# A change to a kernel

A Trainium2 kernel in Tile. Each change is traced through the code before it is run; then its result is given, and at the end why.

## The inputs

From the reference program:

~~~python
D_MODEL = 1024
BATCH = 1
SEQ = 256
DEPTH = 1
HEAD_DIM = 64
N_MOBA_HEADS = 6
N_DIL_HEADS = 6
N_MEM_HEADS = 4
N_MEM = 256
MOBA_BLOCK = 256
MOBA_TOPK = 3
MOBA_QCHUNK = 128
DIL_PATTERNS = ((128, 1), (512, 4), (2048, 16))
DIL_BLOCK = 128
D_FF = 2816
CONV_WIDTH = 3
ROPE_THETA = 10000.0
EPS = 1e-6
N_BRANCHES = 3
MOBA_W = N_MOBA_HEADS * HEAD_DIM
DIL_W = N_DIL_HEADS * HEAD_DIM
MEM_W = N_MEM_HEADS * HEAD_DIM
IN_COLS = 3 * MOBA_W + 3 * DIL_W + MEM_W + N_BRANCHES * D_MODEL
DEPTH_2 = 2
CHUNK = 64
Q_BLOCK = 128
LN_EPS = 1e-5
DEEPNORM_ALPHA = (2 * DEPTH_2) ** 0.25
DEEPNORM_BETA = (8 * DEPTH_2) ** -0.25
FFN_RES = 0.5
H_A = 8
HD_A = 64
ROT_A = HD_A // 4
ROPE_THETA_2 = 500000.0
A_W = H_A * 2 * HD_A
H_B = 16
P_B = 64
D_INNER = H_B * P_B
G_B = 2
N_B = 128
CONV_B = 4
CONV_DIM = D_INNER + 2 * G_B * N_B
H_C = 16
HD_C = 64
C_W = H_C * HD_C
N_BRANCH = 3
BR_W = 1024
_SEGMENTS = (A_W, A_W, A_W, D_INNER, CONV_DIM, H_B, C_W, C_W, C_W, N_BRANCH * D_MODEL)
def setup_inputs(seed=0):
    out = dict(first_inputs(seed))
    for name, value in second_inputs(seed + 1).items():
        if name != "x":
            out[name + "_2"] = value
    return out
def setup_inputs(seed=0):
    import zlib
    import numpy as np
    out = dict(_drawn_inputs(seed))
    spreads = {}
    factors = {'mix_norm_g': 8.0,
     'mem_norm_g': 8.0,
     'moba_q_norm_g': 8.0,
     'moba_k_norm_g': 8.0,
     'dil_q_norm_g': 8.0,
     'dil_k_norm_g': 8.0,
     'mem_q_norm_g': 8.0,
     'mem_k_norm_g': 8.0,
     'ffn_norm_g': 3.871,
     'ffn_conv_b': 7.688,
     'gate_bias_2': 8.0,
     'diff_lambda_2': 6.242,
     'diff_subln_g_2': 33.284,
     'ssm_conv_b_2': 8.0,
     'ssm_A_log_2': 27.856,
     'ssm_D_2': 29.426,
     'ssm_norm_g_2': 26.473}
    for name, (base, spread) in spreads.items():
        noise = np.random.default_rng([zlib.crc32(name.encode()), seed]).standard_normal(out[name].shape)
        drawn = base * np.exp(spread * noise) if base else spread * noise
        out[name] = jnp.asarray(drawn.astype(out[name].dtype))
    for name, factor in factors.items():
        out[name] = (out[name] * factor).astype(out[name].dtype)
    return out
~~~

## The kernel

This version passes the check below. Parts that the changes do not touch are left out, as marked.

~~~python
import math
from collections import deque
import numpy as np
import concourse.bass as bass
import concourse.tile as tile
from concourse import mybir
F32 = mybir.dt.float32
F32R = mybir.dt.float32r
BF16 = mybir.dt.bfloat16
I32 = mybir.dt.int32
AF = mybir.ActivationFunctionType
ALU = mybir.AluOpType
AX = mybir.AxisListType
S = 256
D = 1024
KD = 8
NFF = 22
FF = 2816
BIG = -1.0e30
ALPHA = 4.0 ** 0.25
N_UNITS = 642
NB = 8
NRAW = 4
NSLAB = 16
LAG = 1
TAIL = 6
EXTRA = 4
SLACK = 1000.0
MORE = 4000.0
LOW = 4
DMA_SCRATCH = 1024
def lam_init(layer):
    return 0.8 - 0.6 * math.exp(-0.3 * layer)
def _consts():
    i = np.arange(128)[:, None]
    j = np.arange(128)[None, :]
    c64 = np.arange(64)[None, :]
    same = (i // 64) == (j // 64)
    f = np.float32
    cf = np.concatenate([
        (i == j).astype(f),
        -(i >= j).astype(f),
        -np.ones((128, 128), f),
        (same & (i <= j)).astype(f),
        same.astype(f),
        (same & (i % 64 == 63)).astype(f),
        np.broadcast_to(i == 63, (128, 128)).astype(f),
        np.broadcast_to(i == 127, (128, 128)).astype(f),
        (i % 64 == c64).astype(f),
        (c64 >= i % 64).astype(f),
    ], axis=1)
    t = np.concatenate([i + 0 * j, (i + 128) + 0 * j, (i + 128) + 0 * j], axis=1)
    s = np.concatenate([j + 0 * i, j + 0 * i, (j + 128) + 0 * i], axis=1)
    dist = t - s
    mult = ((dist >= 0) & (dist <= 128)).astype(f) + ((dist >= 0) & (dist % 4 == 0)) + ((dist >= 0) & (dist % 16 == 0))
    mult = mult.astype(f)
    masks = np.concatenate([
        np.where(j > i, f(BIG), f(0)),
        np.where(i >= j, f(BIG), f(0)),
        np.where(i < 64, f(BIG), f(0)) + 0 * c64.astype(f),
        np.where(mult == 0, f(BIG), f(0)),
        mult,
    ], axis=1).astype(f)
    return np.ascontiguousarray(cf), np.ascontiguousarray(masks)
def _rot_tables():
    inv = (500000.0 ** (-(np.arange(8, dtype=np.float32) * np.float32(2.0) / np.float32(16.0)).astype(np.float64))).astype(np.float32)
    ang = (np.arange(S, dtype=np.float32)[:, None] * inv[None, :]).astype(np.float32)
    return np.cos(ang.astype(np.float64)).astype(np.float32), np.sin(ang.astype(np.float64)).astype(np.float32)
def _inv_freq():
    return (10000.0 ** (-(np.arange(32, dtype=np.float32) / np.float32(32.0)).astype(np.float64))).astype(np.float32)
class Slots:
    def __init__(self, items):
        self.free = deque(items)
    def get(self):
        return self.free.popleft()
    def put(self, *xs):
        for x in xs:
            self.free.append(x)
    def __len__(self):
        return len(self.free)
class Rot:
    def __init__(self, items):
        self.items = items
        self.i = 0
    def __call__(self):
        x = self.items[self.i % len(self.items)]
        self.i += 1
        return x
class Clock:
    COST = {"act": (100.0, 0.83), "dve": (75.0, 1.04), "pool": (250.0, 1.7)}
    def __init__(self):
        self.t = {"pe": 0.0, "act": 0.0, "dve": 0.0, "pool": 0.0, "dma": 0.0}
        self.wrote = {}
        self.read = {}
        self.mark = 0.0
    def blocks(self, ap):
        dims = list(ap.ap)
        lo = ap.offset % dims[0][0] if dims[0][0] else ap.offset
        hi = lo + sum(st * (n - 1) for st, n in dims[1:])
        return [(ap.name, i) for i in range(lo // 128, hi // 128 + 1)]
    def op(self, eng, cost, outs, ins, wait=0.0, tail=0.0):
        t = max(self.t[eng], wait)
        for ap in ins:
            for k in self.blocks(ap):
# ... lines 105 to 120 left out
    def __init__(self, eng, name, clock):
        self.eng, self.name, self.clock = eng, name, clock
# ... lines 123 to 148 left out
    def __init__(self, nc, clock):
        self.tensor = nc.tensor
        self.scalar = Engine(nc.scalar, "act", clock)
        self.vector = Engine(nc.vector, "dve", clock)
        self.gpsimd = Engine(nc.gpsimd, "pool", clock)
        self.sync = Engine(nc.sync, "dma", clock)
class Side:
    def __init__(self, clock, width=4):
        self.wait = deque()
        self.live = []
        self.width = width
        self.clock = clock
    def add(self, g):
        self.wait.append([max(self.clock.t["act"], self.clock.t["dve"]) + 190.0, g])
    def fill(self):
        while len(self.live) < self.width and self.wait:
            self.live.append(self.wait.popleft())
    def advance(self, e):
        c = self.clock
        c.mark = 0.0
        try:
            got = next(e[1])
        except StopIteration:
            self.live.remove(e)
            return True
        e[0] = c.t["pe"] + 500.0 if got is None else max(got, c.mark + 190.0)
        return got is not None
    def tick(self):
        self.fill()
        for e in list(self.live):
            if e[0] <= self.clock.t["pe"] and self.advance(e):
                return
    def force(self):
        self.fill()
        for e in sorted(self.live, key=lambda e: e[0]):
            if self.advance(e):
                return True
        return False
    def drain(self):
        while self.live or self.wait:
            assert self.force(), "side work cannot advance"
class Builder:
    def __init__(self, tc, aps, pools, upto=None):
        self.tc, self.a = tc, aps
        self.clock = Clock()
        self.nc = Chip(tc.nc, self.clock)
        self.sb, self.ps = pools
        self.desc = []
        self.upto = upto
        self.side = Side(self.clock)
        self.alloc()
    def t(self, name, shape, dt=F32):
        return self.sb.tile(shape, dt, name=name)
    def shared(self, place, shape, dt):
        self.n_shared += 1
        x = self.sb.tile(shape, dt, name=f"{place}_{self.n_shared}", tag=place)
        self.place[x.name] = place
        return x
    def alloc(self):
        t = self.t
        self.n_shared = 0
        self.place = {}
        self.banks = Slots([self.ps.tile([128, 512], F32, name=f"bank{i}") for i in range(8)])
        self.raw = [t(f"raw{i}", [128, 1024]) for i in range(NRAW)]
        self.wslot = Slots([(t(f"wh{i}", [128, 1024], F32R), t(f"wl{i}", [128, 1024], F32R)) for i in range(NB)])
        self.units = {}
        self.lent = {}
        self.hold = False
        self.retire = False
        self.rel = deque()
        self.refs = {}
        self.n_dma = self.n_split = self.n_take = 0
        self.X = t("X", [128, 2, 1024])
        self.XH = t("XH", [128, KD, S], F32R)
        self.XL = t("XL", [128, KD, S], F32R)
        self.osl = Slots([self.shared(f"o{i}", [128, KD, S], F32R) for i in range(4)])
        self.slab = Slots([self.shared(f"slab{i}", [128, 1024], F32) for i in range(NSLAB)])
        self.t1 = Rot([t(f"ta{i}", [128, 256]) for i in range(5)])
        self.t2 = Rot([t(f"tb{i}", [128, 512]) for i in range(2)])
        self.ws = Slots([t(f"ws{i}", [128, 64]) for i in range(4)])
        self.cf = t("cf", [128, 1152])
        c = self.cf
        self.ident = c[:, 0:128]
        self.tneg = c[:, 128:256]
        self.oneg = c[:, 256:384]
        self.ctri = c[:, 384:512]
        self.csame = c[:, 512:640]
        self.cend = c[:, 640:768]
        self.clast = [c[:, 768:896], c[:, 896:1024]]
        self.i64 = c[:, 1024:1088]
        self.tri64 = c[:, 1088:1152]
        self.bf = t("bf", [128, 832], BF16)
        b = self.bf
        self.identb = b[:, 0:128]
        self.mcaus = b[:, 128:256]
        self.mstick = b[:, 256:384]
        self.mdiff = b[:, 384:448]
        self.mdil = b[:, 448:832]
        self.pf = t("pf", [128, 490])
        p = self.pf
# ... lines 249 to 265 left out
    def flag(self, key):
        self.ready1[key] = max(self.clock.t["act"], self.clock.t["dve"]) + 190.0
    def after(self, *keys):
        while any(k not in self.ready1 for k in keys):
            yield None
        t = max(self.ready1[k] for k in keys)
        if t > self.clock.t["pe"]:
            yield t
    def slab1(self):
        while not len(self.slab):
            assert self.side.force(), "no slab"
        return self.slab.get()
    def slabs(self, n):
        return [self.slab1() for _ in range(n)]
    def timed(self, f, *args):
        self.clock.mark = 0.0
        f(*args)
        return self.clock.mark + 190.0
    def need(self, banks=0, slabs=0):
        while len(self.banks) < banks + 3 or len(self.slab) < slabs:
            yield None
    def borrow(self, n):
        self.retire = False
        for _ in range(n):
            u = tuple(self.shared(self.place[x.name], [128, 1024], F32R) for x in self.slabs(2))
            self.lent[id(u)] = u
            self.wslot.put(u)
    def unborrow(self):
        self.retire = True
        for _ in range(len(self.wslot)):
            self.wput(self.wslot.get())
    def wput(self, u):
        if self.retire and id(u) in self.lent:
            self.slab.put(*(self.shared(self.place[x.name], [128, 1024], F32) for x in self.lent.pop(id(u))))
        else:
            self.wslot.put(u)
    def _dma_to(self, n):
        while self.n_dma < min(n, N_UNITS):
            self.nc.sync.dma_start(out=self.raw[self.n_dma % NRAW], in_=self.a["wall"][self.n_dma])
            self.n_dma += 1
    def pump(self, lag=LAG, need=0):
        nc, c = self.nc, self.clock
        while len(self.rel) > lag:
            self.wput(self.rel.popleft())
        while self.n_split < N_UNITS and len(self.wslot):
            self._dma_to(self.n_split + 1)
            raw = self.raw[self.n_split % NRAW]
            if self.n_split >= need:
                now = c.t["pe"] + (MORE if self.n_split - self.n_take < LOW else 0.0)
                if c.wrote[raw.name, 0][0] > now or max(c.t["act"], c.t["dve"]) > now + SLACK:
                    break
            u = self.wslot.get()
            wh, wl = u
            nc.scalar.copy(out=wh, in_=raw)
# ... lines 320 to 323 left out
    def take(self, *d):
        n = self.n_take + 1
        if self.n_split < n:
            self.pump(LAG, n)
        if self.n_split < n:
            self.pump(0, n)
        self.desc.append(d)
        u = self.units.pop(self.n_take)
        self.n_take += 1
        return u
    def done(self, u):
        self.rel.append(u)
    def mm(self, out, lhsT, rhs, **kw):
        n = 1
        for d in rhs.shape[1:]:
            n *= d
        self.nc.tensor.matmul(out, lhsT, rhs, **kw)
        slow = rhs.dtype == F32 or (rhs.dtype == F32R and n < 256)
        self.clock.op("pe", n * (4 if slow else 1) / 2.4, [out], [lhsT, rhs], 0.0, 60.0)
    def tr(self, out, in_):
        self.nc.tensor.transpose(out, in_, self.ident)
        self.clock.op("pe", 54.0, [out], [in_], 0.0, 60.0)
    def mm3(self, out, lh, ll, rh, rl, start, stop):
        self.mm(out, lh, rh, start=start, stop=False)
        self.mm(out, lh, rl, start=False, stop=False)
        self.mm(out, ll, rh, start=False, stop=stop)
        if not self.hold:
            self.pump()
        self.side.tick()
    def rstd(self, ss, n, scale, eps):
        v = self.st()[:, 0:n]
        r = self.st()[:, 0:n]
        self.nc.vector.tensor_scalar(out=v, in0=ss, scalar1=scale, scalar2=eps, op0=ALU.mult, op1=ALU.add)
        self.nc.gpsimd.tensor_tensor(out=r, in0=v, in1=self.mhalf[:, 0:n], op=ALU.pow)
        return r
    def split(self, src, h, l, scale=None):
        nc = self.nc
        if scale is None:
            nc.scalar.copy(out=h, in_=src)
            nc.vector.tensor_tensor(out=l, in0=src, in1=h.bitcast(F32), op=ALU.subtract)
        else:
            nc.scalar.activation(h, src, AF.Copy, scale=scale)
            nc.vector.scalar_tensor_tensor(out=l, in0=src, scalar=scale, in1=h.bitcast(F32), op0=ALU.mult, op1=ALU.subtract)
    def to_T(self, src, half, H, L):
        for c in range(2):
            b = self.banks.get()
            bv = b.rearrange("p (k t) -> p k t", k=4)
            for k in range(4):
                self.tr(bv[:, k, :], src[:, (4 * c + k) * 128:(4 * c + k + 1) * 128])
            o = (slice(None), slice(4 * c, 4 * c + 4), slice(half * 128, half * 128 + 128))
            self.split(bv, H[o], L[o])
            self.banks.put(b)
    def proj_a(self, H, L, evac, *d):
        us = [self.take("a", *d, q) for q in range(4)]
        for half in range(2):
# ... lines 379 to 387 left out
            self.banks.put(bank)
    def mm_b(self, out, u, H, L, tok=slice(0, S)):
        wh, wl = u
        for k in range(KD):
            c = slice(k * 128, k * 128 + 128)
            self.mm3(out, wh[:, c], wl[:, c], H[:, k, tok], L[:, k, tok], k == 0, k == KD - 1)
    def pair_b(self, ds, H, L):
        b = self.banks.get()
        bv = b.rearrange("p (c t) -> p c t", c=2)
        for ct in range(2):
            u = self.take("b", *ds[ct])
            self.mm_b(bv[:, ct, :], u, H, L)
            self.done(u)
        return b, bv
    def lead_a(self, ds, mid, evac, H=None, L=None, more=None):
        H = self.XH if H is None else H
        L = self.XL if L is None else L
# ... lines 405 to 428 left out
    def __init__(self, B):
        self.B = B
        self.out = None
        self.emitted = set()
    def emit(self, half):
        if half not in self.emitted:
            self.emitted.add(half)
            self.tr(half)
class Mid(Epilogue):
    def __init__(self, B, x, g, H, L, half=1):
        super().__init__(B)
        self.x, self.g, self.H, self.L = x, g, H, L
    def tok(self):
        def f():
            self.y = self.B.rms_tok(self.x, self.g)
        self.ready = self.B.timed(f)
    def tr(self, half):
        self.B.to_T(self.y, half, self.H, self.L)
        self.B.slab.put(self.y)
class KOuter:
    def __init__(self, B, n, name, tail, epi):
        self.B, self.n, self.name, self.epi = B, n, name, epi
        self.q = {}
        self.next = 0
        self.first_tail = n - tail
        self.u = {}
        self.acc = None
    def unit(self, i):
        if i not in self.u:
            self.u[i] = self.B.take("k", *self.name, i)
        return self.u[i]
    def put(self, i, h, l):
        self.q[i] = (h, l)
    def mms(self, i, half, g):
        B = self.B
        if self.acc is None:
            self.acc = [[B.banks.get() for _ in range(2)] for _ in range(2)]
        wh, wl = self.unit(i)
        h, l = self.q[i]
        hs = slice(half * 128, half * 128 + 128)
        c = slice(g * 512, g * 512 + 512)
        B.mm3(self.acc[half][g], h[:, hs], l[:, hs], wh[:, c], wl[:, c], i == 0, i == self.n - 1)
    def run(self, upto):
        while self.next < min(upto, self.first_tail):
            i = self.next
            for half in range(2):
                for g in range(2):
                    self.mms(i, half, g)
            self.B.done(self.u[i])
            self.next += 1
    def finish(self):
        B = self.B
# ... lines 481 to 491 left out
        def tr0():
            self.epi.tr(0)
            B.hold = False
# ... lines 495 to 507 left out
    def __init__(self, B, gname, alpha=ALPHA, out=None):
        super().__init__(B)
        self.alpha, self.out = alpha, out
        self.gb = B.slabs(2)
        for i in range(2):
            B.nc.sync.dma_start(out=self.gb[i], in_=B.a[gname][i])
# ... lines 514 to 532 left out
    def tr(self, half):
        if self.out is None:
            self.B.to_T(self.B.X[:, half, :], half, self.B.XH, self.B.XL)
class RmsEpi(Epilogue):
    def __init__(self, B, gname):
        super().__init__(B)
        self.y = [None, None]
        self.g = None
        if gname is not None:
            self.g = B.slab1()
            B.nc.sync.dma_start(out=self.g, in_=B.a[gname])
    def tok(self, half, acc):
        B, nc = self.B, self.B.nc
        x = B.X[:, half, :]
        if acc is not None:
            for c in range(2):
                cs = slice(c * 512, c * 512 + 512)
                nc.vector.tensor_tensor(out=x[:, cs], in0=x[:, cs], in1=acc[c], op=ALU.add)
        if self.g is None:
            return
        self.y[half] = B.rms_tok(x, self.g)
        if half == 1:
            B.slab.put(self.g)
    def tr(self, half):
        B = self.B
        src = B.X[:, half, :] if self.g is None else self.y[half]
        B.to_T(src, half, B.XH, B.XL)
        if self.g is not None:
            B.slab.put(self.y[half])
class Kernel(Builder):
    def rms_tok(self, x, g):
        nc = self.nc
        y = self.slab1()
        ss = self.st()
        nc.scalar.activation(y, x, AF.Square, accum_out=ss[:, 0:1])
        r = self.rstd(ss[:, 0:1], 1, 1.0 / D, 1e-6)
        nc.vector.scalar_tensor_tensor(out=y, in0=x, scalar=r, in1=g, op0=ALU.mult, op1=ALU.mult)
        return y
    def prologue(self):
        nc, a = self.nc, self.a
        ld = nc.sync.dma_start
        memt = self.slabs(2)
        gm, gx, pt = self.slabs(3)
        mk = self.slabs(2)
        self.cmul = mk[1]
        self.pt = pt
        self.ready1 = {}
        pos = self.t("pos", [128, 2], I32)
        ld(out=memt[0], in_=a["mem"][0])
        ld(out=gm, in_=a["g_mem"])
        ld(out=self.ident, in_=a["cf"][:, 0:128])
        self._dma_to(2)
        ld(out=memt[1], in_=a["mem"][1])
        self._dma_to(NRAW)
        ld(out=self.X[:, 0, :], in_=a["x"][0])
        ld(out=gx, in_=a["g_mix"])
        nc.gpsimd.memset(self.mhalf, -0.5)
        MH, ML = self.osl.get(), self.osl.get()
        ys = [self.rms_tok(memt[0], gm)]
# ... lines 592 to 596 left out
        self.pump(LAG, 4)
        ld(out=self.X[:, 1, :], in_=a["x"][1])
        ld(out=self.pf, in_=a["pf"])
        ld(out=pos, in_=a["pos"])
        ld(out=pt[:, 0:928], in_=a["pt"])
        m0 = Mid(self, self.X[:, 0, :], gx, self.XH, self.XL, 0)
        m0.tok()
        self.xmid = Mid(self, self.X[:, 1, :], gx, self.XH, self.XL)
        def x_steps():
            m0.tr(0)
            self.flag("x0")
            yield 0
            self.xmid.tok()
            yield 0
        self.lead_a([("memkv", 0)], mid, evac, MH, ML, x_steps)
        self.slab.put(*memt, gm, gx)
        self.osl.put(MH, ML)
        self.side.add(self.mem_qk(None, sl, self.pt[:, 320:384], self.msl[0][:, 0:512], 1.0, "mk"))
        ld(out=self.cf[:, 128:1152], in_=a["cf"][:, 128:1152])
        ld(out=mk[0][:, 0:704], in_=a["masks"][:, 0:704])
        ld(out=self.cmul[:, 0:384], in_=a["masks"][:, 704:1088])
        self.side.add(self.setup(pos, mk[0]))
    def setup(self, pos, masks):
        nc, pt = self.nc, self.pt
        tmp = self.slab1()
        nc.vector.tensor_copy(out=self.identb, in_=self.ident)
        nc.vector.tensor_copy(out=self.bf[:, 128:832], in_=masks[:, 0:704])
        yield 0
        self.slab.put(masks)
        yield from self.rope_tables(pos, tmp)
        for l in range(2):
            b = self.gbias[l]
            nc.vector.tensor_scalar(out=b, in0=b, scalar1=0.5, scalar2=None, op0=ALU.mult)
            nc.vector.tensor_scalar(out=self.subg[l], in0=self.subg[l], scalar1=1.0 - lam_init(l), scalar2=None, op0=ALU.mult)
            lv = pt[:, 384 + 256 * l:640 + 256 * l].rearrange("p (i j d) -> p i j d", i=2, j=2)
            pr = tmp[:, 512:640].rearrange("p (i d) -> p i d", i=2)
            sm = tmp[:, 640:644]
            nc.vector.tensor_tensor(out=pr, in0=lv[:, :, 0, :], in1=lv[:, :, 1, :], op=ALU.mult)
            nc.vector.tensor_reduce(out=sm[:, 0:2], in_=pr, axis=AX.X, op=ALU.add)
            nc.scalar.activation(sm[:, 2:4], sm[:, 0:2], AF.Exp)
            nc.vector.scalar_tensor_tensor(out=self.lam[:, l:l + 1], in0=sm[:, 3:4], scalar=-lam_init(l), in1=sm[:, 2:3], op0=ALU.add, op1=ALU.subtract)
            yield 0
        self.slab.put(tmp)
        self.flag("setup")
    def qk_norm(self, src, n, scale, eps):
        nc = self.nc
        sq = self.t2()[:, 0:n * 64]
        nc.scalar.activation(sq, src, AF.Square)
        ss = self.st()
        nc.vector.tensor_reduce(out=ss[:, 0:n], in_=sq.rearrange("p (h d) -> p h d", d=64), axis=AX.X, op=ALU.add)
        return self.rstd(ss[:, 0:n], n, scale, eps)
    def mem_qk(self, src, slab, gain, out, scale, key):
        nc = self.nc
        y = slab[:, 0:512].rearrange("p (h c) -> p h c", h=2)
        for half in range(2):
            r = self.rsm[key][half]
            y3 = y[:, half, :].rearrange("p (h d) -> p h d", d=64)
            nc.vector.tensor_tensor(out=y3, in0=y3, in1=r[:, :, None].to_broadcast([128, 4, 64]), op=ALU.mult)
            nc.vector.tensor_tensor(out=y3, in0=y3, in1=gain[:, None, :].to_broadcast([128, 4, 64]), op=ALU.mult)
        yield 0
        yield from self.need(1)
        b = self.banks.get()
        bv = b.rearrange("p (k h t) -> p k h t", k=2, h=2)
        for half in range(2):
            for k in range(2):
                self.tr(bv[:, k, half, :], y[:, half, k * 128:k * 128 + 128])
        nc.scalar.activation(out, b, AF.Copy, scale=scale)
        self.banks.put(b)
        self.slab.put(slab)
        self.flag(key)
    def mem_evac(self, key, slab, half, src):
        nc = self.nc
        nc.vector.tensor_copy(out=slab[:, half * 256:half * 256 + 256], in_=src)
        r = self.qk_norm(src, 4, 1.0 / 64, 1e-6)
        keep = self.t(f"rm_{key}_{half}", [128, 4])
        nc.vector.tensor_copy(out=keep, in_=r)
        self.rsm.setdefault(key, []).append(keep)
    def mem_kv(self):
        v = lambda x: x.rearrange("p (h c) -> p h c", h=2)
        self.rsm = {}
        self.msl = self.slabs(2)
        self.mkt, self.mv, self.mqt = v(self.msl[0][:, 0:512]), v(self.msl[0][:, 512:1024]), v(self.msl[1][:, 0:512])
        sl = self.slab1()
        def evac(half, g, bank):
            self.nc.scalar.copy(out=self.mv[:, half, :], in_=bank[:, 256:512])
            self.mem_evac("mk", sl, half, bank[:, 0:256])
            self.banks.put(bank)
        return sl, evac
    def rope_tables(self, pos, tmp):
        nc = self.nc
        pt = self.pt
        TS = lambda o, i, s1, o1, s2=None, o2=None: nc.vector.tensor_scalar(out=o, in0=i, scalar1=s1, scalar2=s2, op0=o1, **({"op1": o2} if o2 is not None else {}))
        ang, k, nh, sn, cs = (tmp[:, 64 * i:64 * i + 64] for i in range(5))
        pf = tmp[:, 320:322]
        nc.vector.tensor_copy(out=pf, in_=pos)
        for h in range(2):
            TS(ang[:, 32 * h:32 * h + 32], pt[:, 896:928], pf[:, h:h + 1], ALU.mult)
        M1 = 1.5 * 2.0 ** 23
        M2 = 1.5 * 2.0 ** 34
        TS(k, ang, float(np.float32(1.0 / (2 * math.pi))), ALU.mult)
        TS(k, k, M1, ALU.add)
        TS(k, k, M1, ALU.subtract)
        TS(nh, k, M2, ALU.add)
        TS(nh, nh, M2, ALU.subtract)
        nc.vector.tensor_tensor(out=k, in0=k, in1=nh, op=ALU.subtract)
        yield 0
        two_pi = 2 * math.pi
        parts = []
        for bits in (5, 16, 27):
            c = math.floor(two_pi * 2.0 ** bits) / 2.0 ** bits
            parts.append(c)
            two_pi -= c
        parts.append(float(np.float32(two_pi)))
        for c in parts:
            for n in (nh, k):
                nc.vector.scalar_tensor_tensor(out=ang, in0=n, scalar=-c, in1=ang, op0=ALU.mult, op1=ALU.add)
            yield 0
        lim = 3.1415925
        TS(ang, ang, lim, ALU.min, -lim, ALU.max)
        nc.scalar.activation(sn, ang, AF.Sin)
        nc.scalar.activation(k, ang, AF.Abs)
        TS(k, k, -1.0, ALU.mult, math.pi / 2, ALU.add)
        nc.scalar.activation(cs, k, AF.Sin)
        yield 0
        self.tab = self.slab1()
        tv = self.tab.rearrange("p (h w s d) -> p h w s d", h=2, w=2, s=4)
        g = pt[:, 0:256].rearrange("p (s d) -> p s d", s=4)
        for h in range(2):
            cb = cs[:, None, 32 * h:32 * h + 32].to_broadcast([128, 4, 32])
            sb = sn[:, None, 32 * h:32 * h + 32].to_broadcast([128, 4, 32])
            nc.vector.tensor_tensor(out=tv[:, h, 0, :, 0:32], in0=g[:, :, 0:32], in1=cb, op=ALU.mult)
            nc.vector.tensor_tensor(out=tv[:, h, 0, :, 32:64], in0=g[:, :, 32:64], in1=cb, op=ALU.mult)
            nc.vector.scalar_tensor_tensor(out=tv[:, h, 1, :, 0:32], in0=g[:, :, 32:64], scalar=-1.0, in1=sb, op0=ALU.mult, op1=ALU.mult)
            nc.vector.tensor_tensor(out=tv[:, h, 1, :, 32:64], in0=g[:, :, 0:32], in1=sb, op=ALU.mult)
            for s in (0, 2):
                TS(tv[:, h, :, s, :], tv[:, h, :, s, :], 0.125, ALU.mult)
            yield 0
# ... lines 734 to 761 left out
        mm = self.mm
# ... lines 763 to 765 left out
        wk = self.slab.get()
        ws = self.ws.get()
        rows = [slice(64 * h, 64 * h + 64) for h in range(2)]
# ... lines 769 to 810 left out
        ov = o[:, 0:256].rearrange("p (q h d) -> p q h d", q=2, h=2)
# ... lines 812 to 822 left out
    def post1(self, g, sl, qk):
# ... lines 824 to 826 left out
        for half in range(2):
# ... lines 828 to 833 left out
            A = tv[:, half, 0, :, None, :]
# ... lines 835 to 854 left out
    def block1(self):
# ... lines 856 to 859 left out
        V = room[0:2]
        Vv = [v.rearrange("p (h c) -> p h c", h=2) for v in V]
        mqs = self.slab1()
        def evac_v(half, i, bank):
            if i == 0:
                nc.scalar.copy(out=Vv[0][:, half, :], in_=bank)
            else:
                nc.scalar.copy(out=Vv[1][:, half, 0:256], in_=bank[:, 0:256])
                self.mem_evac("mq", mqs, half, bank[:, 256:512])
            self.banks.put(bank)
# ... lines 870 to 884 left out
            def evac(half, bank, g=g, sl=sl):
                nc.vector.tensor_copy(out=sl[:, half * 512:half * 512 + 512], in_=bank)
                r = self.qk_norm(bank, 8, 1.0 / 64, 1e-6)
                keep = self.t(f"r1_{g}_{half}", [128, 8])
                nc.vector.tensor_copy(out=keep, in_=r)
                self.rs1[g][half] = keep
# ... lines 891 to 912 left out
        def part(j):
            self.split(ms[j], mh[:, j, :], ml[:, j, :], 0.5)
            ko.put(j, mh[:, j, :], ml[:, j, :])
# ... lines 916 to 1018 left out
    def mixer(self, l, mid, epi):
        nc = self.nc
        T = nc.vector.tensor_tensor
        STT = nc.vector.scalar_tensor_tensor
        side = self.side
        self.ready1 = {}
        tl = lambda sl, i: sl[i // 4].rearrange("p (k t) -> p k t", k=4)[:, i % 4, :]
        nc.sync.dma_start(out=self.wdt, in_=self.a["wdt"][l])
        XB = self.slabs(3)
        xb = lambda c: tl(XB, c)
        def xconv(c0, b, bv):
            ys = [self.t1() for _ in range(2)]
            ws = [self.xconv[l][:, c0 + x, :] for x in range(2)]
            for x in range(2):
                nc.scalar.activation(ys[x], bv[:, x, :], AF.Identity, bias=ws[x][:, 4:5], scale=ws[x][:, 3:4])
            for d in (1, 2, 3):
                for x in range(2):
                    STT(out=ys[x][:, d:S], in0=bv[:, x, 0:S - d], scalar=ws[x][:, 3 - d:4 - d], in1=ys[x][:, d:S], op0=ALU.mult, op1=ALU.add)
            for x in range(2):
                nc.scalar.activation(xb(c0 + x), ys[x], AF.Silu)
            self.banks.put(b)
        Z = self.slabs(2)
        def evac_z(half, g, bank):
            nc.scalar.activation(Z[half][:, g * 512:g * 512 + 512], bank, AF.Silu)
            self.banks.put(bank)
        self.unborrow()
        self.lead_a([("zb", l, 0), ("zb", l, 1)], mid, evac_z)
        self.ready1["z"] = Z
        bd = self.banks.get()
        dT = self.btok.rearrange("p h n -> p (h n)")
        for i in range(6):
            b, bv = self.pair_b([("xbc", l, 2 * i), ("xbc", l, 2 * i + 1)], self.XH, self.XL)
            xconv(2 * i, b, bv)
            if i == 0:
                nc.scalar.copy(out=self.wdh[:, 0, :], in_=self.wdt)
                T(out=self.wdh[:, 1, :], in0=self.wdt, in1=self.wdh[:, 0, :].bitcast(F32), op=ALU.subtract)
            elif i == 1:
                for k in range(KD):
                    c = slice(k * 16, k * 16 + 16)
                    self.mm3(bd[0:16, 0:256], self.wdh[:, 0, c], self.wdh[:, 1, c], self.XH[:, k, :], self.XL[:, k, :], k == 0, k == KD - 1)
                nc.scalar.copy(out=dT[0:16, :], in_=bd[0:16, 0:256])
            elif i == 2:
                for half in range(2):
                    nc.tensor.transpose(bd[:, 256 + half * 16:272 + half * 16], dT[0:16, half * 128:half * 128 + 128], self.ident[0:16, 0:16])
                T(out=self.dts[:, 0, :].rearrange("p (h c) -> p h c", h=2), in0=bd[:, 256:288].rearrange("p (h c) -> p h c", h=2),
                  in1=self.dtb[l][:, None, :].to_broadcast([128, 2, 16]), op=ALU.add)
                self.banks.put(bd)
        nc.scalar.preload_act_table_set("natural_log_exp_and_others")
        OB = (self.osl.get(), self.osl.get())
        OC = (self.osl.get(), self.osl.get())
        side.add(self.mamba(l, xb, XB, OB))
        for g in range(2):
            qc, kc, vc = self.slabs(3)
            for nm, dst, sc in (("qc", qc, 0.125), ("kc", kc, 1.0)):
                for u in range(2):
                    c = 4 * g + 2 * u
                    b, bv = self.pair_b([(nm, l, c), (nm, l, c + 1)], self.XH, self.XL)
                    nc.scalar.activation(dst[:, u * 512:u * 512 + 512], b, AF.Copy, scale=sc)
                    self.banks.put(b)
            def evac(half, bank, vc=vc):
                nc.scalar.copy(out=vc[:, half * 512:half * 512 + 512], in_=bank)
# ... lines 1080 to 1084 left out
        for g in range(2):
            ts = {}
            for nm in ("qa", "ka"):
                sl = self.slab1()
                def evac(half, bank, sl=sl, nm=nm):
                    nc.scalar.activation(sl[:, half * 512:half * 512 + 512], bank, AF.Copy, scale=0.125 if nm == "qa" else 1.0)
                self.proj_a(self.XH, self.XL, evac, nm, l, g)
                ts[nm] = sl
                side.add(self.post2(sl, (nm, g)))
            va = self.slab1()
            def evac(half, bank, va=va):
                nc.scalar.copy(out=va[:, half * 512:half * 512 + 512], in_=bank)
            self.proj_a(self.XH, self.XL, evac, "va", l, g)
            qts.append(ts["qa"])
            self.refs["diff", g] = [4, [ts["ka"], va]]
            for h in range(4):
                side.add(self.diff(l, 4 * g + h, g, tl([ts["qa"]], h), tl([ts["ka"]], h), va.rearrange("p (h c) -> p h c", h=2)[:, :, h * 128:h * 128 + 128]))
        while "mamba" not in self.ready1 or self.ready1.get(("stick", 0), 0) + self.ready1.get(("stick", 1), 0) < 8:
            assert side.force()
        M = self.slabs(2)
        mt = lambda j: tl(M, j)
        def merge(r, first, O):
            for j in range(8):
                b = self.banks.get()
                bv = b.rearrange("p (c t) -> p c t", c=2)
                for x, (h, lo) in enumerate(((self.XH, self.XL), O)):
                    u = self.take("b", "gb"[x], l, r, j)
                    self.mm_b(bv[:, x, :], u, h, lo)
                    self.done(u)
                th = self.t1()
                nc.scalar.activation(th, bv[:, 0, :], AF.Tanh, bias=self.gbias[l][:, r * 8 + j:r * 8 + j + 1], scale=0.5)
                if first:
                    STT(out=mt(j), in0=th, scalar=1.0, in1=bv[:, 1, :], op0=ALU.add, op1=ALU.mult)
                else:
                    STT(out=th, in0=th, scalar=1.0, in1=bv[:, 1, :], op0=ALU.add, op1=ALU.mult)
                    T(out=mt(j), in0=mt(j), in1=th, op=ALU.add)
                self.banks.put(b)
                yield j
# ... lines 1123 to 1125 left out
        OA = (self.osl.get(), self.osl.get())
# ... lines 1127 to 1136 left out
        for j in merge(0, False, OA):
            self.split(mt(j), mh[:, j, :], ml[:, j, :], 0.5)
            ko.put(j, mh[:, j, :], ml[:, j, :])
            ko.run(j)
# ... lines 1141 to 1144 left out
    def count(self, key):
        self.ready1[key] = self.ready1.get(key, 0) + 1
        if key in self.refs:
            self.refs[key][0] -= 1
            if self.refs[key][0] == 0:
                self.slab.put(*self.refs.pop(key)[1])
    def post2(self, sl, key):
        nc = self.nc
        T = nc.vector.tensor_tensor
# ... lines 1154 to 1181 left out
    def diff(self, l, h, g, q, k, v):
        nc = self.nc
        mm = self.mm
        yield from self.after(("qa", g), ("ka", g))
        yield from self.need(2, 1)
        sc = [self.banks.get() for _ in range(2)]
        wk = self.slab.get()
        ws = self.ws.get()
        rows = [slice(64 * m, 64 * m + 64) for m in range(2)]
        for s, r in zip(sc, rows):
            mm(s[:, 0:128], q[r, 0:128], k[r, 0:128], start=True, stop=False)
        for s, r in zip(sc, rows):
            mm(s[:, 128:384], q[r, 128:256], k[r, :], start=False, stop=False)
        for s in sc:
            mm(s[:, 64:128], self.identb, self.mdiff, start=False, stop=False)
            mm(s[:, 320:384], self.identb, self.mdiff, start=False, stop=True)
        yield 0
        p = [wk[:, 0:512], wk[:, 512:1024]]
        st = self.softmax_pair(ws, sc, (128, 256), None, p)
        cc = ws[:, 32:34]
        nc.vector.scalar_tensor_tensor(out=cc[:, 0:2], in0=st[1][:, 8:10], scalar=self.lam[:, l:l + 1], in1=st[0][:, 4:6], op0=ALU.mult, op1=ALU.mult)
        c0 = 0
        for i, w in enumerate((128, 256)):
            nc.vector.scalar_tensor_tensor(out=p[0][:, c0:c0 + w], in0=p[1][:, c0:c0 + w], scalar=cc[:, i:i + 1], in1=p[0][:, c0:c0 + w], op0=ALU.mult, op1=ALU.add)
            c0 += w
        yield 0
        tb = sc[1]
        for i in range(3):
            self.tr(tb[:, i * 128:i * 128 + 128], p[0][:, i * 128:i * 128 + 128])
        nc.scalar.copy(out=p[1][:, 0:384], in_=tb[:, 0:384])
        yield 0
        o = sc[0]
        mm(o[:, 0:128], p[1][:, 0:128], v[:, 0, :], start=True, stop=True)
        mm(o[:, 128:256], p[1][:, 128:256], v[:, 0, :], start=True, stop=False)
        mm(o[:, 128:256], p[1][:, 256:384], v[:, 1, :], start=False, stop=True)
        yield 0
        ot = q
        ss = ws[:, 36:48]
        for i in range(2):
            nc.scalar.activation(ot[:, 128 * i:128 * i + 128], o[:, 128 * i:128 * i + 128], AF.Square, accum_out=ss[:, i:i + 1])
        r0 = st[0][:, 8:10]
        nc.vector.tensor_tensor(out=ss[:, 2:4], in0=ss[:, 0:2], in1=r0, op=ALU.mult)
        nc.vector.tensor_tensor(out=ss[:, 2:4], in0=ss[:, 2:4], in1=r0, op=ALU.mult)
        r = self.rstd(ss[:, 2:4], 2, 1.0 / 128, 1e-5)
        nc.vector.tensor_tensor(out=ss[:, 4:6], in0=r, in1=r0, op=ALU.mult)
        nc.vector.tensor_tensor(out=ot.rearrange("p (q e) -> p q e", q=2), in0=o[:, 0:256].rearrange("p (q e) -> p q e", q=2),
                                in1=ss[:, 4:6, None].to_broadcast([128, 2, 128]), op=ALU.mult)
        self.banks.put(*sc)
        self.slab.put(wk)
        self.ws.put(ws)
        yield 0
        self.count(("diff", g))
        self.flag(("ot", h))
    def diff_out(self, l, h, ot, OA):
        yield from self.after(("ot", h))
        yield from self.need(1)
        tb = self.banks.get()
        for i in range(2):
            self.tr(tb[:, 128 * i:128 * i + 128], ot[:, 128 * i:128 * i + 128])
        self.split(tb[:, 0:256], OA[0][:, h, :], OA[1][:, h, :], self.subg[l])
        self.banks.put(tb)
        self.count("fin")
    def stick(self, p, g, q, k, v, OC):
        nc = self.nc
        mm = self.mm
        yield from self.need(2, 1)
        zs = [self.banks.get() for _ in range(2)]
        wk = self.slab.get()
        rows = [slice(64 * h, 64 * h + 64) for h in range(2)]
        for z, r in zip(zs, rows):
            mm(z[:, 0:256], k[r, 0:128], q[r, 0:256], start=True, stop=False)
        for z, r in zip(zs, rows):
            mm(z[:, 256:384], k[r, 128:256], q[r, 128:256], start=False, stop=False)
        for z in zs:
            mm(z[:, 0:128], self.identb, self.mstick, start=False, stop=False)
            mm(z[:, 256:384], self.identb, self.mstick, start=False, stop=True)
        yield 0
        sp = [wk[:, 0:512], wk[:, 512:1024]]
        for h in range(2):
            s = sp[h][:, 0:384]
            z = zs[h][:, 0:384]
            nc.scalar.activation(s, z, AF.Abs)
            nc.scalar.activation(s, s, AF.Exp, scale=-1.0)
            nc.scalar.activation(s, s, AF.Ln, bias=1.0)
            nc.vector.scalar_tensor_tensor(out=s, in0=z, scalar=0.0, in1=s, op0=ALU.max, op1=ALU.add)
        yield 0
        for h in range(2):
            s, z = sp[h], zs[h]
            mm(z[:, 0:256], self.tneg, s[:, 0:256], start=False, stop=False, skip_group_check=True)
            mm(z[:, 128:256], self.oneg, s[:, 256:384], start=False, stop=False, skip_group_check=True)
            mm(z[:, 256:384], self.tneg, s[:, 256:384], start=False, stop=True, skip_group_check=True)
        yield 0
        for h in range(2):
            nc.scalar.activation(sp[h][:, 0:384], zs[h][:, 0:384], AF.Exp)
        yield 0
        o = zs[0]
        for h in range(2):
            ov = o[64 * h:64 * h + 64, :]
            vh = slice(64 * h, 64 * h + 64)
            mm(ov[:, 0:256], v[:, 0, vh], sp[h][:, 0:256], start=True, stop=False)
            mm(ov[:, 128:256], v[:, 1, vh], sp[h][:, 256:384], start=False, stop=True)
        yield 0
        self.split(o[:, 0:256], OC[0][:, p, :], OC[1][:, p, :])
        self.banks.put(*zs)
        self.slab.put(wk)
        self.count(("stick", g))
    def mamba(self, l, xb, XB, OB):
        nc = self.nc
        T = nc.vector.tensor_tensor
        STT = nc.vector.scalar_tensor_tensor
        A = nc.scalar.activation
        mm = self.mm
        d = self.dts
        dt, ac, dte, ea, dc = (d[:, i, :] for i in range(1, 6))
        tmp = self.st()[:, 0:32]
        A(tmp, d[:, 0, :], AF.Abs)
        A(tmp, tmp, AF.Exp, scale=-1.0)
        A(tmp, tmp, AF.Ln, bias=1.0)
        STT(out=dt, in0=d[:, 0, :], scalar=0.0, in1=tmp, op0=ALU.max, op1=ALU.add)
        ex = self.st()[:, 0:16]
        A(ex, self.alog[l], AF.Exp)
        av = self.cbm[:, 0, 0:32]
        STT(out=av.rearrange("p (h c) -> p h c", h=2), in0=dt.rearrange("p (h c) -> p h c", h=2), scalar=-1.0,
# ... lines 1305 to 1307 left out
        b = self.banks.get()
        mm(b[:, 0:32], self.ctri, av, start=True, stop=True)
        nc.vector.tensor_copy(out=ac, in_=b[:, 0:32])
        yield 0
        mm(b[:, 32:64], self.cend, ac, start=True, stop=True)
        mm(b[:, 64:80], self.clast[1], ac[:, 0:16], start=True, stop=True)
        mm(b[:, 80:96], self.clast[0], ac[:, 16:32], start=True, stop=True)
        T(out=dte, in0=b[:, 32:64], in1=ac, op=ALU.subtract)
        nc.vector.tensor_scalar(out=dte, in0=dte, scalar1=0.0, scalar2=None, op0=ALU.min)
        A(dte, dte, AF.Exp)
        A(ea, ac, AF.Exp)
        A(dc, b[:, 64:96], AF.Exp)
        self.banks.put(b)
        yield 0
        for g in range(2):
            hd = lambda t, half: t[:, half * 16 + g * 8:half * 16 + g * 8 + 8]
            yield from self.need(0, 4)
            XS, XD, W1, W2 = (self.slab.get() for _ in range(4))
            hin, t = W2[:, 0:512], W2[:, 512:1024]
            BT, CT = xb(8 + g), xb(10 + g)
            b3 = lambda a: a[:, :, None].to_broadcast([128, 8, 64])
            v3 = lambda a: a.rearrange("p (h d) -> p h d", h=8)
            D, XE = W1[:, 0:512], W1[:, 512:1024]
            def make_d(half):
                T(out=v3(D), in0=b3(hd(ac, half)), in1=self.i64[:, None, :].to_broadcast([128, 8, 64]), op=ALU.mult)
            make_d(0)
            for half in range(2):
# ... lines 1335 to 1405 left out
            Z = self.ready1["z"]
# ... lines 1407 to 1430 left out
    def stop(self, name):
        if self.upto != name:
            return False
        for h in range(2):
            self.nc.sync.dma_start(out=self.a["out"][h], in_=self.X[:, h, :])
        return True
# ... lines 1437 to 1473 left out
    def a_cols(d):
        if d[0] == "memkv":
            return v["w_mem_kv"][0]
        if d[0] == "win_v":
            return cat([va, hd(vd, 0)], axis=1) if d[1] == 0 else cat([hd(vd, 1), hd(vd, 2), w_in[:, 2304:2560]], axis=1)
        if d[0] == "win_qk":
            return cat([hd(w, d[1]) for w in (qa, ka, qd, kd)], axis=1)
        if d[1] == "ua":
            return up[d[0]][:, FF * d[2]:FF * d[2] + 512]
        c = base[d[0]] + 512 * d[2]
        return wm[d[1]][:, c:c + 512]
# ... lines 1485 to 1543 left out
def trace(nc, small, upto=None):
    aps = {}
    for n, a in small.items():
        aps[n] = nc.dram_tensor(f"in_{n}_dram", a.shape, mybir.dt.from_np(a.dtype), kind="ExternalInput").ap()
    aps["wall"] = nc.dram_tensor("in_wall_dram", (N_UNITS, 128, 1024), F32, kind="ExternalInput").ap()
    aps["out"] = nc.dram_tensor("out_0_dram", (2, 128, 1024), F32, kind="ExternalOutput").ap()
    with tile.TileContext(nc) as tc:
        with tc.tile_pool(name="sb", bufs=1) as sb, tc.tile_pool(name="ps", bufs=1, space=bass.MemoryType.PSUM) as ps, tc.manual_schedule():
            k = Kernel(tc, aps, (sb, ps), upto)
            k.main()
    return k.desc
def kernel(**inputs):
    import concourse.bacc as _bacc
    from concourse.bass_utils import run_bass_kernel_spmd as _run
    v = {n: np.asarray(a) for n, a in inputs.items()}
    nc = _bacc.Bacc("TRN2", target_bir_lowering=False, num_devices=1, dynamic_dma_scratch_size=DMA_SCRATCH)
    small = _small(v)
    desc = trace(nc, small)
    arrays = {f"in_{n}_dram": np.ascontiguousarray(a) for n, a in small.items()}
    arrays["in_wall_dram"] = _pack(desc, v)
    r = _run(nc, [arrays], core_ids=[0])
    return r.results[0]["out_0_dram"].reshape(1, S, D)
~~~

## The check

Each version is built for the chip and then run in the instruction-level simulator with its race detector on. The run must end, and the outputs must be finite and agree with the reference within bounds. A version can fail by a data race, a semaphore race, a deadlock, NaN or inf, wrong values, a read of memory that it has not written, or a refusal by the build. The simulator fills memory that was never written with NaN and refuses most reads of bytes that still belong to an earlier tile. Tile gives a tile its slot at its first write; tiles of one tag take their slots in the order in which the code first writes them, while other ready work may be reordered; a deadlock over slots is found when the kernel is built.

## Change 1, to the kernel above

~~~diff
--- before.py
+++ after.py
@@ -25,6 +25,7 @@
 LAG = 1
 TAIL = 6
 EXTRA = 4
+PAIRS = 2
 SLACK = 1000.0
 MORE = 4000.0
 LOW = 4
@@ -39,8 +40,6 @@
     f = np.float32
     cf = np.concatenate([
         (i == j).astype(f),
-        -(i >= j).astype(f),
-        -np.ones((128, 128), f),
         (same & (i <= j)).astype(f),
         same.astype(f),
         (same & (i % 64 == 63)).astype(f),
@@ -48,6 +47,8 @@
         np.broadcast_to(i == 127, (128, 128)).astype(f),
         (i % 64 == c64).astype(f),
         (c64 >= i % 64).astype(f),
+        -(i >= j).astype(f),
+        -np.ones((128, 128), f),
     ], axis=1)
     t = np.concatenate([i + 0 * j, (i + 128) + 0 * j, (i + 128) + 0 * j], axis=1)
     s = np.concatenate([j + 0 * i, j + 0 * i, (j + 128) + 0 * i], axis=1)
@@ -213,6 +214,7 @@
         self.wslot = Slots([(t(f"wh{i}", [128, 1024], F32R), t(f"wl{i}", [128, 1024], F32R)) for i in range(NB)])
         self.units = {}
         self.lent = {}
+        self.want = 0
         self.hold = False
         self.retire = False
         self.rel = deque()
@@ -226,17 +228,18 @@
         self.t1 = Rot([t(f"ta{i}", [128, 256]) for i in range(5)])
         self.t2 = Rot([t(f"tb{i}", [128, 512]) for i in range(2)])
         self.ws = Slots([t(f"ws{i}", [128, 64]) for i in range(4)])
-        self.cf = t("cf", [128, 1152])
+        self.cf = t("cf", [128, 896])
         c = self.cf
         self.ident = c[:, 0:128]
-        self.tneg = c[:, 128:256]
-        self.oneg = c[:, 256:384]
-        self.ctri = c[:, 384:512]
-        self.csame = c[:, 512:640]
-        self.cend = c[:, 640:768]
-        self.clast = [c[:, 768:896], c[:, 896:1024]]
-        self.i64 = c[:, 1024:1088]
-        self.tri64 = c[:, 1088:1152]
+        self.ctri = c[:, 128:256]
+        self.csame = c[:, 256:384]
+        self.cend = c[:, 384:512]
+        self.clast = [c[:, 512:640], c[:, 640:768]]
+        self.i64 = c[:, 768:832]
+        self.tri64 = c[:, 832:896]
+        self.neg = t("neg", [128, 256], F32R)
+        self.tneg = self.neg[:, 0:128]
+        self.oneg = self.neg[:, 128:256]
         self.bf = t("bf", [128, 832], BF16)
         b = self.bf
         self.identb = b[:, 0:128]
@@ -295,7 +298,10 @@
         for _ in range(len(self.wslot)):
             self.wput(self.wslot.get())
     def wput(self, u):
-        if self.retire and id(u) in self.lent:
+        if self.want and id(u) not in self.lent:
+            self.want -= 1
+            self.pair.put(u)
+        elif self.retire and id(u) in self.lent:
             self.slab.put(*(self.shared(self.place[x.name], [128, 1024], F32) for x in self.lent.pop(id(u))))
         else:
             self.wslot.put(u)
@@ -612,7 +618,8 @@
         self.slab.put(*memt, gm, gx)
         self.osl.put(MH, ML)
         self.side.add(self.mem_qk(None, sl, self.pt[:, 320:384], self.msl[0][:, 0:512], 1.0, "mk"))
-        ld(out=self.cf[:, 128:1152], in_=a["cf"][:, 128:1152])
+        ld(out=self.cf[:, 128:896], in_=a["cf"][:, 128:896])
+        ld(out=mk[0][:, 704:960], in_=a["cf"][:, 896:1152])
         ld(out=mk[0][:, 0:704], in_=a["masks"][:, 0:704])
         ld(out=self.cmul[:, 0:384], in_=a["masks"][:, 704:1088])
         self.side.add(self.setup(pos, mk[0]))
@@ -621,6 +628,7 @@
         tmp = self.slab1()
         nc.vector.tensor_copy(out=self.identb, in_=self.ident)
         nc.vector.tensor_copy(out=self.bf[:, 128:832], in_=masks[:, 0:704])
+        nc.vector.tensor_copy(out=self.neg, in_=masks[:, 704:960])
         yield 0
         self.slab.put(masks)
         yield from self.rope_tables(pos, tmp)
@@ -1067,6 +1075,8 @@
         OB = (self.osl.get(), self.osl.get())
         OC = (self.osl.get(), self.osl.get())
         side.add(self.mamba(l, xb, XB, OB))
+        self.pair = Slots([])
+        self.want = PAIRS
         for g in range(2):
             qc, kc, vc = self.slabs(3)
             for nm, dst, sc in (("qc", qc, 0.125), ("kc", kc, 1.0)):
@@ -1101,6 +1111,7 @@
                 side.add(self.diff(l, 4 * g + h, g, tl([ts["qa"]], h), tl([ts["ka"]], h), va.rearrange("p (h c) -> p h c", h=2)[:, :, h * 128:h * 128 + 128]))
         while "mamba" not in self.ready1 or self.ready1.get(("stick", 0), 0) + self.ready1.get(("stick", 1), 0) < 8:
             assert side.force()
+        self.wslot.put(*self.pair.free)
         M = self.slabs(2)
         mt = lambda j: tl(M, j)
         def merge(r, first, O):
@@ -1244,45 +1255,49 @@
     def stick(self, p, g, q, k, v, OC):
         nc = self.nc
         mm = self.mm
+        A = nc.scalar.activation
         yield from self.need(2, 1)
-        zs = [self.banks.get() for _ in range(2)]
+        while not len(self.pair):
+            yield None
+        za, zb = (self.banks.get() for _ in range(2))
         wk = self.slab.get()
-        rows = [slice(64 * h, 64 * h + 64) for h in range(2)]
-        for z, r in zip(zs, rows):
-            mm(z[:, 0:256], k[r, 0:128], q[r, 0:256], start=True, stop=False)
-        for z, r in zip(zs, rows):
-            mm(z[:, 256:384], k[r, 128:256], q[r, 128:256], start=False, stop=False)
-        for z in zs:
-            mm(z[:, 0:128], self.identb, self.mstick, start=False, stop=False)
-            mm(z[:, 256:384], self.identb, self.mstick, start=False, stop=True)
-        yield 0
-        sp = [wk[:, 0:512], wk[:, 512:1024]]
+        hl = self.pair.get()
+        two = lambda x, c: x.rearrange("p (h q) -> p h q", h=2)[:, :, c:c + 128]
         for h in range(2):
-            s = sp[h][:, 0:384]
-            z = zs[h][:, 0:384]
-            nc.scalar.activation(s, z, AF.Abs)
-            nc.scalar.activation(s, s, AF.Exp, scale=-1.0)
-            nc.scalar.activation(s, s, AF.Ln, bias=1.0)
-            nc.vector.scalar_tensor_tensor(out=s, in0=z, scalar=0.0, in1=s, op0=ALU.max, op1=ALU.add)
-        yield 0
-        for h in range(2):
-            s, z = sp[h], zs[h]
-            mm(z[:, 0:256], self.tneg, s[:, 0:256], start=False, stop=False, skip_group_check=True)
-            mm(z[:, 128:256], self.oneg, s[:, 256:384], start=False, stop=False, skip_group_check=True)
-            mm(z[:, 256:384], self.tneg, s[:, 256:384], start=False, stop=True, skip_group_check=True)
-        yield 0
-        for h in range(2):
-            nc.scalar.activation(sp[h][:, 0:384], zs[h][:, 0:384], AF.Exp)
-        yield 0
-        o = zs[0]
+            r = slice(64 * h, 64 * h + 64)
+            mm(za[:, 256 * h:256 * h + 256], k[r, 0:128], q[r, 0:256], start=h == 0, stop=False)
+            mm(zb[:, 128 * h:128 * h + 128], k[r, 128:256], q[r, 128:256], start=h == 0, stop=False)
+            mm(za[:, 256 * h:256 * h + 128], self.identb, self.mstick, start=False, stop=False)
+            mm(zb[:, 128 * h:128 * h + 128], self.identb, self.mstick, start=False, stop=h == 1)
+        yield 0
+        s = wk[:, 0:768]
+        parts = ((s[:, 0:512], za), (s[:, 512:768], zb[:, 0:256]))
+        for x, z in parts:
+            A(x, z, AF.Abs)
+        A(s, s, AF.Exp, scale=-1.0)
+        A(s, s, AF.Ln, bias=1.0)
+        for x, z in parts:
+            nc.vector.scalar_tensor_tensor(out=x, in0=z, scalar=0.0, in1=x, op0=ALU.max, op1=ALU.add)
+        self.split(s, hl[0][:, 0:768], hl[1][:, 0:768])
+        yield 0
+        for i, x in enumerate(hl):
+            mm(za, self.tneg, x[:, 0:512], start=False, stop=False, skip_group_check=True)
+            mm(two(za, 128), self.oneg, x[:, 512:768], start=False, stop=i == 1, skip_group_check=True)
+            mm(zb[:, 0:256], self.tneg, x[:, 512:768], start=False, stop=i == 1, skip_group_check=True)
+        self.pair.put(hl)
+        yield 0
+        for x, z in parts:
+            A(x, z, AF.Exp)
+        yield 0
+        o = za
         for h in range(2):
             ov = o[64 * h:64 * h + 64, :]
             vh = slice(64 * h, 64 * h + 64)
-            mm(ov[:, 0:256], v[:, 0, vh], sp[h][:, 0:256], start=True, stop=False)
-            mm(ov[:, 128:256], v[:, 1, vh], sp[h][:, 256:384], start=False, stop=True)
+            mm(ov[:, 0:256], v[:, 0, vh], s[:, 256 * h:256 * h + 256], start=True, stop=False)
+            mm(ov[:, 128:256], v[:, 1, vh], s[:, 512 + 128 * h:640 + 128 * h], start=False, stop=True)
         yield 0
         self.split(o[:, 0:256], OC[0][:, p, :], OC[1][:, p, :])
-        self.banks.put(*zs)
+        self.banks.put(za, zb)
         self.slab.put(wk)
         self.count(("stick", g))
     def mamba(self, l, xb, XB, OB):
~~~

### Trace

1. Hunks in order.
- `PAIRS = 2`: new constant.
- `_consts`: the two negative blocks move from columns 128:384 to 896:1152 of the DRAM `cf`.
- `alloc`: `self.want = 0`; SBUF `cf` shrinks to [128, 896] and its views are re-based; new F32R tile `neg` [128, 256] holds `tneg`, `oneg`.
- `wput`: diverts up to `want` unlent weight pairs into `self.pair`.
- `prologue`: loads `cf[:, 128:896]`, and DRAM `cf[:, 896:1152]` into `mk[0][:, 704:960]`.
- `setup`: VectorE copy of `masks[:, 704:960]` into `neg`.
- `mixer`: resets `self.pair`, sets `want`; returns the pairs to `wslot` after the stick loop.
- `stick`: both heads now share banks `za` (2 × 256 columns) and `zb` (2 × 128); `s` is `wk[:, 0:768]`, split into an F32R pair `hl`; cumulative matmuls use F32R; `two(za, 128)` is a strided output.

2. Constant layout. New order: ident 0:128, ctri 128:256, csame 256:384, cend 384:512, clast 512:640 and 640:768, i64 768:832, tri64 832:896, tneg 896:1024, oneg 1024:1152. The views in `alloc` match column for column. `mk[0]` is 1024 wide, so 704:960 is in bounds and disjoint from the mask load 0:704. The copy into `neg` is traced before `self.slab.put(masks)`, and `neg` is first read in `stick`, much later. It is a VectorE write with an F32R output, the same form as `l` in `split`; the DMA stays F32 to F32, so no cast is asked of the sync queue. Space: `cf` loses 256 × 4 = 1024 bytes and `neg` gains 1024 bytes, net zero.

3. Pair supply. Does `stick` ever obtain `hl`? `pump` runs `self.wput(self.rel.popleft())` while `len(self.rel) > lag`. With `want = 2`, the first two unlent units released during the `qc` projections go to `pair`; `want` reaches 0. `wslot` then circulates 8 − 2 = 6 units, plus any lent ones. `pair_b` holds one unit at a time and `proj_a` takes four, so 6 suffices. `stick` checks `need(2, 1)` and then loops on `len(self.pair)` with `yield None`. If it yields there, banks or slabs may have been taken by the time it resumes. Banks had a margin of 3; the slab had none, and an empty `get` would raise at trace time. Whether that occurs depends on the schedule in `Clock`, partly left out. It stays a possibility only. After all 8 sticks are counted both pairs are back through `self.pair.put(hl)`, and `self.wslot.put(*self.pair.free)` restores 8. The second layer makes a fresh `Slots([])`.

4. Reuse of `hl`. `split` writes `hl[0][:, 0:768]` and `hl[1][:, 0:768]`, tiles named `wh*`/`wl*`; the reads are `x[:, 0:512]` and `x[:, 512:768]`, all written. Earlier matmul readers and the later `pump` copy touch the same tile, so Tile tracks those orders across engines.

5. Score matmuls, run by hand. `k[r, ...]` and `q[r, ...]` have 64 partitions, with `r` = 0:64 then 64:128.
- h=0: M1 `za[:, 0:256]`, rows 0–63, start. M2 `zb[:, 0:128]`, rows 0–63, start. M3 mask into `za[:, 0:128]`, 128 rows. M4 mask into `zb[:, 0:128]`, 128 rows.
- h=1: M5 `za[:, 256:512]`, rows 64–127, no start. M6 `zb[:, 128:256]`, rows 64–127. M7, M8 masks on `za[:, 256:384]`, `zb[:, 128:256]`.

Written-bits: M1 clears the bits of the whole bank on all four quadrants, since the output has 128 partitions. M5 finds clear bits at 256:512 and overwrites; M6 likewise after M2. Masks accumulate where bits are set. The values are right.

6. Row tiles. The Trainium skill, "TensorE: Matmul & The Clock Gate", states that the tile row follows the operands' start partition and that matmuls in distinct row groups run concurrently, starting a few nanoseconds apart. M1 is therefore row tile 0 and M5 row tile 64. Both write bank `za`, all 128 partitions, so every quadrant is shared. M2 and M6 stand in the same relation on `zb`. In the passing code `zip(zs, rows)` gave each row tile its own bank: rows 0:64 always to `zs[0]`, rows 64:128 always to `zs[1]`. That separation is removed.

7. Is anything ordering M1 and M5? The Trainium skill, "PSUM — Partial Sum Buffer", states that different row tiles may not access one bank at the same time, that software must synchronise them, and that two such writes into one bank and quadrant raise the collision error. Tile serialises same-bank pairs of two different engines; two TensorE instructions get queue order only, with no semaphore. The eight matmuls are issued through `self.mm` back to back with no `yield` and no wait. Between M1 and M5 lie the full-height M3 and M4. Matmuls start and complete in program order, yet matmuls in distinct row groups run concurrently, so start order does not establish that M1's writes have finished before M5's begin. The Trainium skill does not say that a full-height matmul in between acts as the required synchronisation. No line of the kernel closes this. Disjoint columns do not help, since the collision is by bank and quadrant. The finding is an unsynchronised same-bank pair from different row tiles, present in every `stick` call; the one doubt is whether the interposed mask matmuls count as ordering.

8. Cumulative matmuls. For i=0 and i=1, `tneg` on `x[:, 0:512]` covers both heads' first key block; every column of `za` had its bit set by M1 or M5. `two(za, 128)` addresses columns 128:256 and 384:512, the second query block of each head, 256 elements matching `x[:, 512:768]`, with contiguous runs of 128 inside one bank. `tneg` on `x[:, 512:768]` goes to `zb[:, 0:256]`. This equals the old arithmetic with hi and lo summed. Masked entries have z = −1e30, softplus 0, and split to zeros. `stop=False` stays on the first `za` group, and `skip_group_check=True` is set on the later cumulative writes; what the check does about the open group is not printed.

9. Output matmuls. `ov = za[64h:64h+64]` are column tiles with full-height operands, in disjoint quadrants, each with its own start. `s[:, 256h:256h+256]` and `s[:, 512+128h:640+128h]` give 0:256, 512:640 and 256:512, 640:768, the right heads. The Exp reads of `za` precede these writes as a cross-engine dependency on one tile.

10. Weighing. Layout, space, bit state and arithmetic close. The trace-time slab shortage of step 3 is possible only on some schedules. The same-bank writes from row tiles 0 and 64 in steps 6 and 7 occur on every schedule, at the first `stick` of layer 0. The forecast is a PSUM bank conflict reported as a data race at `mm(za[:, 256:512], ...)`, with a pass possible if the mask matmuls are taken as ordering.

Verdict before the run: it fails with a data race (chance of passing: 36 in 100).

### Result

The version failed with a data race.

~~~text
PsumBankConflict: PSUM bank conflict (core 0): PE WRITE(bank3_66) and the earlier PE WRITE(bank3_66) both use PSUM bank 3, partitions 0-31, and nothing orders them: the earlier instruction is PE instruction #4635 and engine PE is only synchronized with PE instructions through #4592. PSUM collision: two Tensor Engine matmuls from different row tiles (stationary operands at SBUF partitions 0 and 64, tiling mode 64x128) write the same PSUM bank quadrant (partitions 0-127 and 0-127) without ordering. The PE array runs different row tiles of one tiling mode concurrently; on trn2 this is NRT error 1004 (PSUM_COLLISION) at 4 or more fp32 columns per matmul and silently wrong sums at 1-2 columns.
Prior Instruction I-6388 :  PE Matmult out=[dt.float32@bank3_66_set:[[512, 128], [1, 256]]] in=[dt.float32@slab3_8_101_set:[[1024, 64], [1, 256]], dt.float32@slab14_19_112_set:[[1024, 64], [1, 128]]] start_tensor_calc=True stop_tensor_calc=False tile_size=(64, 128) tile_position=(0, 0) 
Current Instruction I-6392 :  PE Matmult out=[dt.float32@bank3_66_set+256:[[512, 128], [1, 256]]] in=[dt.float32@slab3_8_101_set+65536:[[1024, 64], [1, 256]], dt.float32@slab14_19_112_set+65536:[[1024, 64], [1, 128]]] start_tensor_calc=False stop_tensor_calc=False tile_size=(64, 128) tile_position=(64, 0) 
~~~

## Trying a fix

Steps 6 and 7 found it: I-6388 and I-6392 are M1 and M5, positions (0, 0) and (64, 0), both writing bank3_66; instruction #4635 is the earlier one, and PE is synchronized only through #4592. M2 and M6 repeat the slip in `zb`. One bank per head removes both pairs.

~~~diff
--- before.py
+++ after.py
@@ -1257,20 +1257,18 @@
         mm = self.mm
         A = nc.scalar.activation
-        yield from self.need(2, 1)
-        while not len(self.pair):
+        while not len(self.pair) or len(self.banks) < 5 or not len(self.slab):
             yield None
         za, zb = (self.banks.get() for _ in range(2))
         wk = self.slab.get()
         hl = self.pair.get()
-        two = lambda x, c: x.rearrange("p (h q) -> p h q", h=2)[:, :, c:c + 128]
-        for h in range(2):
+        for h, z in enumerate((za, zb)):
             r = slice(64 * h, 64 * h + 64)
-            mm(za[:, 256 * h:256 * h + 256], k[r, 0:128], q[r, 0:256], start=h == 0, stop=False)
-            mm(zb[:, 128 * h:128 * h + 128], k[r, 128:256], q[r, 128:256], start=h == 0, stop=False)
-            mm(za[:, 256 * h:256 * h + 128], self.identb, self.mstick, start=False, stop=False)
-            mm(zb[:, 128 * h:128 * h + 128], self.identb, self.mstick, start=False, stop=h == 1)
+            mm(z[:, 0:256], k[r, 0:128], q[r, 0:256], start=True, stop=False)
+            mm(z[:, 256:384], k[r, 128:256], q[r, 128:256], start=False, stop=False)
+            mm(z[:, 0:128], self.identb, self.mstick, start=False, stop=False)
+            mm(z[:, 256:384], self.identb, self.mstick, start=False, stop=True)
         yield 0
         s = wk[:, 0:768]
-        parts = ((s[:, 0:512], za), (s[:, 512:768], zb[:, 0:256]))
+        parts = ((s[:, 0:384], za[:, 0:384]), (s[:, 384:768], zb[:, 0:384]))
         for x, z in parts:
             A(x, z, AF.Abs)
@@ -1282,7 +1280,8 @@
         yield 0
         for i, x in enumerate(hl):
-            mm(za, self.tneg, x[:, 0:512], start=False, stop=False, skip_group_check=True)
-            mm(two(za, 128), self.oneg, x[:, 512:768], start=False, stop=i == 1, skip_group_check=True)
-            mm(zb[:, 0:256], self.tneg, x[:, 512:768], start=False, stop=i == 1, skip_group_check=True)
+            for h, z in enumerate((za, zb)):
+                c = 384 * h
+                mm(z[:, 128:256], self.oneg, x[:, c + 256:c + 384], start=False, stop=False, skip_group_check=True)
+                mm(z[:, 0:384], self.tneg, x[:, c:c + 384], start=False, stop=i == 1, skip_group_check=True)
         self.pair.put(hl)
         yield 0
@@ -1294,6 +1293,6 @@
             ov = o[64 * h:64 * h + 64, :]
             vh = slice(64 * h, 64 * h + 64)
-            mm(ov[:, 0:256], v[:, 0, vh], s[:, 256 * h:256 * h + 256], start=True, stop=False)
-            mm(ov[:, 128:256], v[:, 1, vh], s[:, 512 + 128 * h:640 + 128 * h], start=False, stop=True)
+            mm(ov[:, 0:256], v[:, 0, vh], s[:, 384 * h:384 * h + 256], start=True, stop=False)
+            mm(ov[:, 128:256], v[:, 1, vh], s[:, 384 * h + 256:384 * h + 384], start=False, stop=True)
         yield 0
         self.split(o[:, 0:256], OC[0][:, p, :], OC[1][:, p, :])
~~~

Head 0 keeps `za`, head 1 keeps `zb`, each in 384 columns, so no bank gets two row tiles. Heads start at columns 0 and 384 of `s`; the F32R pair, `neg` and the shared Exp, Ln and split stay. Matmul costs in `Clock` shift the schedule, so pair, 5 banks and a slab are now tested together. Left are a waiting cycle over slots and a fault the race hid; both seem unlikely. Chance of passing: 85 in 100.

The patched version passed the check.

The run confirms that one bank per head removes the conflict; the version was not run on a chip. The patch cures the fault and keeps the F32R pair, `neg` and the shared Exp, Ln and split. It gives up matmuls that span both heads and the strided output: each half of the pair now takes four cumulative matmuls, not three. The combined wait on pair, banks and slab was not tested alone, so its need is unproven.

## Why change 1 failed

The deciding rule comes from the Trainium skill, "PSUM — Partial Sum Buffer": different row tiles must not use one bank at once, and software has to synchronise them. Before the change, `zip(zs, rows)` protected these lines with one bank per row tile. The skill and the message both give error 1004 on trn2 when such writes overlap at 4 or more columns, and these have 256; whether the matmuls between keep them apart on a chip was not tried.

The trace in hindsight. Steps 6 and 7 decided it. The result settles step 7's doubt for the checker: interposed mask matmuls do not order the pair. It also settles one doubt about the build, which succeeded: no empty slab `get` (step 3). The patched version tests pair, banks and slab in one loop, so nothing can be taken between the tests, but the failing version had not met that shortage. Step 3's claim that 6 units suffice rested partly on left-out lines of `pump` and `proj_a`.

To carry over. When a change packs several heads into one PSUM bank, read the start partition of each matmul's operands. Operands of part of the height that start at different row tile positions, such as 64-partition operands at 0 and at 64, are different row tiles. If they run in one tiling mode and their outputs share a quadrant of that bank, give them separate banks, or put a wait or an explicit drain between them. Disjoint columns and other matmuls issued in between did not count as ordering here.
